# A change to a kernel

A Trainium2 kernel in Tile for eight cores. Each change is traced through the code before it is run; then its result is given, and at the end why.

## The inputs

From the reference program:

~~~python
D_MODEL = 1024
BATCH = 1
SEQ = 2048
DEPTH = 1
N_MEM = 256
HEAD_DIM = 64
SB_HEADS = 6
DSA_HEADS = 6
MEM_HEADS = 4
SB_W = SB_HEADS * HEAD_DIM
DSA_W = DSA_HEADS * HEAD_DIM
MEM_W = MEM_HEADS * HEAD_DIM
MIX_W = SB_W + DSA_W + MEM_W
KV_RANK = 128
IDX_HEADS = 8
IDX_DIM = 32
TOPK_MAX = 256
N_BUCKETS = 32
MAX_DISTANCE = 128
BLOCK_Q = 128
RMS_EPS = 1e-6
IN_SPLITS = (SB_W, SB_W, SB_W, SB_W,
             DSA_W, KV_RANK, DSA_W, IDX_HEADS * IDX_DIM, IDX_DIM, IDX_HEADS,
             MEM_W, MEM_W)
IN_COLS = sum(IN_SPLITS)
kernel_name = "hymba_sb_dsa_mem_hybrid"
_drawn_inputs = setup_float32
def setup_float32(seed: int = 0) -> dict:
    key = jax.random.key(0)
    ks = jax.random.split(key, 12)
    f32 = jnp.float32
    x = jax.random.normal(ks[0], (BATCH, SEQ, D_MODEL), f32)
    mem = jax.random.normal(ks[1], (BATCH, N_MEM, D_MODEL), f32)
    pre_norm_g = 1.0 + 0.05 * jax.random.normal(ks[2], (DEPTH, D_MODEL), f32)
    post_norm_g = 1.0 + 0.05 * jax.random.normal(ks[3], (DEPTH, D_MODEL), f32)
    w_in = jax.random.normal(ks[4], (DEPTH, D_MODEL, IN_COLS), f32) * D_MODEL ** -0.5
    w_uk = jax.random.normal(ks[5], (DEPTH, KV_RANK, DSA_HEADS, HEAD_DIM), f32) * KV_RANK ** -0.5
    w_uv = jax.random.normal(ks[6], (DEPTH, KV_RANK, DSA_HEADS, HEAD_DIM), f32) * KV_RANK ** -0.5
    kv_norm_g = 1.0 + 0.05 * jax.random.normal(ks[7], (DEPTH, KV_RANK), f32)
    w_mem_kv = jax.random.normal(ks[8], (DEPTH, D_MODEL, 2 * MEM_W), f32) * D_MODEL ** -0.5
    w_out = jax.random.normal(ks[9], (DEPTH, MIX_W, D_MODEL), f32) * MIX_W ** -0.5
    rel_bias = 0.5 * jax.random.normal(ks[10], (N_BUCKETS, DSA_HEADS), f32)
    return {"x": x, "mem": mem, "pre_norm_g": pre_norm_g, "post_norm_g": post_norm_g,
            "w_in": w_in, "w_uk": w_uk, "w_uv": w_uv, "kv_norm_g": kv_norm_g,
            "w_mem_kv": w_mem_kv, "w_out": w_out, "rel_bias": rel_bias}
def setup_float32(seed=0):
    import zlib
    import numpy as np
    out = dict(_drawn_inputs(seed))
    spreads = {}
    factors = {'kv_norm_g': 4.053}
    for name, (base, spread) in spreads.items():
        noise = np.random.default_rng([zlib.crc32(name.encode()), seed]).standard_normal(out[name].shape)
        drawn = base * np.exp(spread * noise) if base else spread * noise
        out[name] = __import__('jax').numpy.asarray(drawn.astype(out[name].dtype))
    for name, factor in factors.items():
        out[name] = (out[name] * factor).astype(out[name].dtype)
    return out
def setup_inputs():
    return {k: jnp.asarray(v).astype(jnp.bfloat16) for k, v in setup_float32(0).items()}
~~~

## The kernel

This version passes the check below. Parts that the changes do not touch are left out, as marked.

~~~python
import contextlib
import math
import numpy as np
import ml_dtypes
import concourse.bass as bass
import concourse.tile as tile
from concourse.libnrt import PhysicalAddress, get_dma_mask_from_physical, logical_to_physical_core_id
from concourse import mybir
from concourse.bass_isa import ReduceOp
from concourse.alu_op_type import AluOpType as A
AF = mybir.ActivationFunctionType
F32 = mybir.dt.float32
BF = mybir.dt.bfloat16
FH = mybir.dt.float16
FR = mybir.dt.float32r
PSUM = bass.MemoryType.PSUM
DRAM = bass.MemoryType.DRAM
ET = mybir.EngineType
D = 1024
S = 2048
NQ = 256
HD = 64
EPS = 1e-6
TOPK = 256
N_COARSE = 7
N_FINE = 10
F0 = 8
AHEAD_CARRY = 2
C_SBQ, C_SBK, C_SBV, C_SBG = 0, 384, 768, 1152
C_DQ, C_CKV, C_DG, C_IQ, C_IK, C_IW, C_MQ, C_MG = 1536, 1920, 2048, 2432, 2688, 2720, 2728, 2984
NCOL = 3240
def input_shard_spec():
    return {"w_mem_kv": (None, None, ("core_a", "core_b", "hbm"))}
def _bucket(n):
    n = np.maximum(n, 0)
    nf = np.maximum(n, 1).astype(np.float32)
    large = 16 + (np.log(nf / np.float32(16)) / np.float32(math.log(8.0)) * np.float32(16)).astype(np.int32)
    return np.where(n < 16, n, np.minimum(large, 31))
# ... lines 39 to 55 left out
    core = np.zeros((8, 128, 1024 + 32), np.float32)
# ... lines 57 to 68 left out
def kernel(tc, ins, outs):
# ... lines 70 to 81 left out
    NT = noff[16]
    pid = nc.sync.partition_id()
    evs = [0]
    def evac(out_, in_, scale=None):
        evs[0] += 1
        if evs[0] % 2:
            if scale is None:
                return nc.vector.tensor_copy(out_, in_)
            else:
                return nc.vector.tensor_scalar(out_, in_, scale, None, A.mult)
        else:
            return nc.scalar.activation(out_, in_, AF.Copy, scale=1.0 if scale is None else scale)
    def held(on, f, *args, **kw):
        one = f(*args, **kw)
        for o in on if isinstance(on, list) else [on]:
            tc.add_manual_dep(one.ins, o.ins.name, mybir.DependencyInfo(
                mybir.DependencyClass.Sync, mybir.DependencyReason.DATA), reason="held")
        return one
    stack = contextlib.ExitStack()
    with stack:
        per = stack.enter_context(tc.tile_pool(name="per", bufs=1))
        tmp = stack.enter_context(tc.tile_pool(name="tmp", bufs=2))
        rl = stack.enter_context(tc.tile_pool(name="rl", bufs=8))
        ov = stack.enter_context(tc.tile_pool(name="ov", bufs=1))
        ps = stack.enter_context(tc.tile_pool(name="ps", bufs=1, space=PSUM))
        def bank(shape, dt, nm, b):
            return ps.tile(shape, dt, name=nm, offset=2048 * b)
        MSG = 768 + 256 + 256 + 256 + 128
        com = per.tile([128, 336], BF, name="com")
        core = per.tile([128, 1056], BF, name="core")
        Qa = per.tile([128, 6, 256], BF, name="Qa")
        msgall = per.tile([128, 8, MSG], BF, name="msgall")
        qlat = per.tile([128, 6, 256], BF, name="qlat")
        mqT = per.tile([128, 2, 256], BF, name="mqT")
        gate = per.tile([128, 8, 256], BF, name="gate")
        mix = per.tile([128, 8, 256], BF, name="mix")
        iq4 = per.tile([128, 4, 8, 16], FR, name="iq4")
        identh = per.tile([128, 128], FH, name="identh")
        Wall = per.tile([128, 16, 32], FH, name="Wall")
        Dt = per.tile([128, 6, 32], BF, name="Dt")
        ones = per.tile([128, 128], BF, name="ones")
        selg = per.tile([128, 4], BF, name="selg")
        qlatF = per.tile([128, 6, 256], BF, name="qlatF")
        Ex = per.tile([128, 6, 32], BF, name="Ex")
        safe = per.tile([128, 8], F32, name="safe")
        flag = per.tile([128, 1], mybir.dt.int32, name="flag")
        zer = per.tile([128, 512], BF, name="zer")
        wuv = per.tile([128, 6, 64], BF, name="wuv")
        rstd = per.tile([128, 4], F32, name="rstd")
        po2c = per.tile([128, 2, 256], F32, name="po2c")
        rl2 = per.tile([128, 2, 256], F32, name="rl2")
        mhalf = per.tile([128, 1], F32, name="mhalf")
        kvg = per.tile([128, 2], F32, name="kvg")
        hl = per.tile([128, 1], F32, name="hl")
        preg = per.tile([128, 8], BF, name="preg")
        pregf = per.tile([128, 8], F32, name="pregf")
        kvgb = per.tile([128, 1], BF, name="kvgb")
        rb = per.tile([32, 6], BF, name="rb")
        rb31 = per.tile([32, 6], BF, name="rb31")
        rbd = per.tile([32, 6], BF, name="rbd")
        ss = per.tile([128, 4], F32, name="ss")
        css = per.tile([128, 2], F32, name="css")
        am = per.tile([128, 8], F32, name="am")
# ... lines 145 to 148 left out
        def place(nbytes):
            a = o_[0]
            o_[0] += (nbytes + 31) // 32 * 32
            return a
        O_WQ = place(32768)
        O_WK = place(14336)
        O_WI = place(4736)
        O_XKT = place(4096)
        O_XQ = place(4096)
        O_MEM = place(4096)
        O_MT = place(4096)
        O_WM = place(2048)
        O_MSG = place(3328)
        O_KT = place(1536)
        O_IK = place(1024)
        place(256)
        O_XQT = place(4096)
        O_WU = place(4096)
        O_KE = place(12288)
        O_KO = place(12288)
        O_IKA = place(8192)
        O_S = place(12288)
        O_SB = place(6144)
        O_J = place(6144)
        def ovt(shape, dt, nm, off):
            return ov.tile(shape, dt, name=nm, offset=off)
# ... lines 175 to 188 left out
        wukT = ovt([128, 3, 128], BF, "wukT", O_WU + 1536)
        KE = ovt([128, 3, 2048], BF, "KE", O_KE)
        KO = ovt([128, 3, 2048], BF, "KO", O_KO)
# ... lines 192 to 230 left out
        def normT(src, i0, xt):
            for a in range(2):
                jk = jks[a]
                nc.scalar.activation(jk[:], src[:, a, :], AF.Square, accum_out=ss[:, i0 + a:i0 + a + 1])
                ms = tmp.tile([128, 1], F32, tag="ms", name="ms")
# ... lines 236 to 246 left out
        pai_n = [2]
        def pa(early=0):
            pai[0] += 1
            b = (pai[0] % 2 if pai_n[0] == 2 else pai[0] % 3, (0, 1, 4, 5, 6, 7)[pai[0] % 6])[early]
            return bank([128, 512], F32, f"pa{pai[0]}", b)
        def nb3():
            pai[0] += 1
            return pai[0] % pai_n[0]
        def projT(xt, lhs, outp):
            for k in range(8):
                nc.tensor.matmul(outp, lhs(k), xt[:, k, :], start=(k == 0), stop=(k == 7))
# ... lines 258 to 303 left out
        held(e_kt, nc.sync.dma_start, wuk[:], ins["w_uk"][0].rearrange("r h d -> r (h d)"))
        held(e_kt, nc.sync.dma_start, wuvr[:], ins["w_uv"][0].rearrange("r h d -> r (h d)"))
        held(e_kt, nc.sync.dma_start, kvgb[:], ins["kv_norm_g"][0].rearrange("(p o) -> p o", o=1),
                          allow_slow_non_contiguous=True)
        held(e_kt, nc.sync.dma_start, wq[:, :, 1536:2048], wi[:, :, C_MQ:NCOL])
# ... lines 309 to 312 left out
        with tc.collective(replica_groups=groups,
# ... lines 314 to 324 left out
            sb_t = [ovt([128, 1024], BF, "sb0", O_SB), ovt([128, 2048], BF, "sb1", O_SB + 2048)]
            def pin(one):
                return tc.keep_in_program_order(one)
            mV = msg[:, 0:768].rearrange("p (a c) -> p a c", a=2)
# ... lines 329 to 332 left out
            def f_v(a, half):
                if half == 0:
                    vpk[a] = pa()
                pk = vpk[a]
                for k in range(4 * half, 4 * half + 4):
                    pin(nc.tensor.matmul(pk[:], xkT[:, k, a * 128:(a + 1) * 128], wk[:, k, 384:896],
                                         start=(k == 0), stop=(k == 7)))
                if half == 0:
                    return
                jk = jks[a]
                nc.scalar.activation(jk[:, 0:128], pk[:, 384:512], AF.Square, accum_out=css[:, a:a + 1])
                nc.scalar.activation(mV[:, a, :], pk[:, 0:384], AF.Copy)
                ms = tmp.tile([128, 1], F32, tag="ms", name="ms")
                nc.vector.tensor_scalar(ms[:], css[:, a:a + 1], 1.0 / 128, EPS, A.mult, A.add)
                rs = tmp.tile([128, 1], F32, tag="rs", name="rs")
                nc.gpsimd.tensor_tensor(rs[:], ms[:], mhalf[:, 0:1], A.pow)
                nc.vector.tensor_scalar(mC[:, a, :], pk[:, 384:512], rs[:], None, A.mult)
            def f_sbq(t):
                pk = pa()
                for k in range(8):
                    pin(nc.tensor.matmul(pk[:, 0:256], wq[:, k, 128 * t:128 * t + 128], xqT[:, k, :],
                                         start=(k == 0), stop=(k == 7)))
                nc.vector.tensor_scalar(Qa[0:64, 2 * t, :], pk[0:64, 0:256], 0.125, None, A.mult)
                nc.scalar.activation(Qa[64:128, 2 * t + 1, :], pk[64:128, 0:256], AF.Copy, scale=0.125)
            def f_mt(a):
                pt = bank([128, 8, 128], BF, f"ptm{a}", nb3())
                for k in range(8):
                    pin(nc.tensor.transpose(pt[:, k, :], memx[:, a, k * 128:(k + 1) * 128], ident))
                nc.scalar.activation(mT[:, :, a * 128:(a + 1) * 128], pt[:], AF.Copy)
            def f_ct():
                pt = bank([128, 8, 128], BF, "ptc", nb3())
                for a in range(2):
                    pin(nc.tensor.transpose(pt[:, a, :], mC[:, a, :], ident))
                nc.vector.tensor_copy(mCT, pt[:, 0:2, :].rearrange("p a c -> p (a c)"))
            nc.gpsimd.tensor_copy(wm[:, :, 1, :], wm[:, :, 0, :])
            def f_mk():
                pk = pa()
                for k in range(8):
                    pin(nc.tensor.matmul(pk[:, 0:256], wm[:, k, :, :].rearrange("p a c -> p (a c)"), mT[:, k, :],
                                         start=(k == 0), stop=(k == 7)))
                evac(mMT, pk[:, 0:256])
            def f_mn():
                pk = pa()
                for a in range(2):
                    for k in range(8):
                        pin(nc.tensor.matmul(pk[:, a * 64:a * 64 + 64], mT[:, k, a * 128:(a + 1) * 128],
                                             wm[:, k, 0, :], start=(k == 0), stop=(k == 7)))
                evac(msg[:, 1536:1664], pk[:, 0:128])
            fillers = [lambda: f_v(0, 0), lambda: f_v(0, 1), lambda: f_v(1, 0), lambda: f_v(1, 1),
                       lambda: f_mt(0), lambda: f_mt(1), lambda: f_sbq(0), lambda: f_sbq(1), lambda: f_sbq(2),
                       f_ct, f_mk, f_mn]
            pdi = [0]
            batches = []
            for ci, (qt, kc) in enumerate(((0, 0), (0, 1), (1, 0), (1, 1), (1, 2), (1, 3))):
                for gb in range(2):
                    gs = []
                    for r in range(4):
                        g = qt * 8 + gb * 4 + r
                        lim = min(512, 128 * (g + 1) - 512 * kc)
                        if lim > 0:
                            gs.append((g, r, lim))
                    if gs:
                        batches.append((ci, qt, kc, gb, gs))
            def dots(b):
                ci, qt, kc, gb, gs = b
                rts = []
                for g, r, lim in gs:
                    pdi[0] += 1
                    pd = bank([128, 512], F32, f"pd{pdi[0]}", 4 + pdi[0] % 4)
                    rhs = ikall[32 * r:32 * r + 32, 2 * kc:2 * kc + 2, :].rearrange("p a k -> p (a k)")
                    pin(nc.tensor.matmul(
                        pd[:, 0:lim], iq4[32 * r:32 * r + 32, g // 4, :, :].rearrange("p h q -> p (h q)"),
                        rhs[:, 0:lim], start=True, stop=True, tile_position=(32 * r, 0)))
                    rt = rl.tile([128, 512], FH, tag="rt", name="rt")
                    if pdi[0] % 5 in (0, 2):
                        nc.vector.tensor_scalar(rt[:, 0:lim], pd[:, 0:lim], 0.0, None, A.max)
                    else:
                        nc.scalar.activation(rt[:, 0:lim], pd[:, 0:lim], AF.Relu)
                    rts.append((g, r, lim, rt))
                return rts
            cur = {}
            last_sev = [None]
            def heads(b, rts, end):
                ci, qt, kc, gb, gs = b
                full = 128 * (8 * qt + 1) >= 512 * (kc + 1)
                if ci not in cur:
                    cur[ci] = bank([128, 512], F32, f"sps{ci}", 2 + ci % 2)
                    if not full:
                        pin(nc.tensor.matmul(cur[ci][:], zer[:, 0:128], zer[:, 0:512], start=True, stop=False,
                                             skip_group_check=True))
                sps = cur[ci]
                for g, r, lim, rt in rts:
                    pin(nc.tensor.matmul(sps[32 * r:32 * r + 32, 0:lim], Wall[:, g, :], rt[:, 0:lim],
                                         start=(full and gb == 0), stop=False, skip_group_check=True,
                                         tile_position=(0, 32 * r)))
                if not end:
# ... lines 429 to 435 left out
                else:
                    nc.scalar.activation(dst, sps[:], AF.Copy)
                dsb = sb_t[qt][:, kc * 512:kc * 512 + 512]
                if ci < 4:
                    nc.gpsimd.tensor_copy(dsb, dst)
                else:
                    nc.scalar.activation(dsb, dst, AF.Copy)
            prev = None
            for bi, b in enumerate(batches):
# ... lines 445 to 448 left out
                if fillers:
                    fillers.pop(0)()
            heads(prev[0], prev[1], True)
            for f in fillers:
# ... lines 453 to 455 left out
        def KQ(h):
            return (KE if h % 2 == 0 else KO), h // 2, 64 * (h % 2)
        def Vk(j, c0, c1):
            return msgall[:, j // 2, (j % 2) * 384 + c0:(j % 2) * 384 + c1]
        with tc.issue_after(last_sev[0].ins):
            nc.vector.tensor_copy(kvg[:, 0:1], kvgb[:])
            nc.vector.tensor_scalar(kvg[:, 1:2], kvg[:, 0:1], 0.125, None, A.mult)
            nc.vector.tensor_scalar(wuv[:].rearrange("p h d -> p (h d)"), wuvr[:], kvg[:, 0:1], None, A.mult)
        sm = per.tile([128, 64], F32, name="sm")
        sc = iter(range(64))
        def col():
            i = next(sc)
            return sm[:, i:i + 1]
        L = [1024, 2048]
# ... lines 470 to 478 left out
        def step(q, src, m, width, last):
            nc.vector.tensor_scalar(junk[q][:], src, m, 0.0, A.is_ge, A.add, accum_out=cnt[q])
            nc.vector.tensor_scalar(stp[q], cnt[q], float(TOPK), 1.0 if last else 0.5, A.is_ge, A.subtract)
            return nc.vector.scalar_tensor_tensor(m, stp[q], width, m, A.mult, A.add)
        wid = per.tile([128, 2, N_COARSE], F32, name="wid")
        for q in range(2):
            for i in range(N_COARSE):
                nc.vector.tensor_scalar(wid[:, q, i:i + 1], W[q], 0.5 ** i, None, A.mult)
            nc.vector.tensor_scalar(hw[q], W[q], 0.5 ** N_COARSE + 0.5 ** 8.9, None, A.mult)
            nc.vector.reciprocal(rhw[q], hw[q])
        for q in range(2):
            for it in range(N_COARSE):
                step(q, sb_t[q][:], mid[q], wid[:, q, it:it + 1], False)
            nc.vector.scalar_tensor_tensor(nb[q], mid[q], -1.0, rhw[q], A.mult, A.mult)
            nc.vector.tensor_scalar(nb[q], nb[q], 1.0, None, A.add)
        def sharpen(q):
            return nc.scalar.activation(sh_t[q][:], s_t[q][:], AF.Relu, scale=rhw[q], bias=nb[q])
        def fine(q, it):
            return step(q, sh_t[q][:], midf[q], 0.5 ** it, it == N_FINE - 1)
        def pin(one):
            return tc.keep_in_program_order(one)
        groups_j = [[j] for j in range(8)] + [[8, 9], [10, 11, 12], [13, 14, 15]]
        SP = ovt([128, 6, NT], BF, "SP", O_WK)
        last_sp = []
        fill = []
        def add_proj(c0, done):
            st = {}
            def one(k):
                if k == 0:
                    st["pk"] = pa()
                pin(nc.tensor.matmul(st["pk"][:, 0:256], wq[:, k, c0:c0 + 128], xqT[:, k, :],
                                     start=(k == 0), stop=(k == 7)))
                if k == 7:
                    done(st["pk"])
            for k in range(8):
                fill.append(lambda k=k: one(k))
        dqs = {}
        def dq_done(t):
            def done(pk):
                dqs[t] = tmp.tile([128, 256], BF, tag=f"dq{t}", name="dq")
                nc.scalar.activation(dqs[t][:], pk[:, 0:256], AF.Copy)
            return done
        def wuk_t():
            pt = bank([128, 8, 128], BF, "ptu", nb3())
            for t in range(3):
                pin(nc.tensor.transpose(pt[:, t, :], wuk[:, t * 128:(t + 1) * 128], ident))
            nc.scalar.activation(wukT[:], pt[:, 0:3, :], AF.Copy)
        def ql(t):
            for e in range(2):
                pq = pa()
                pin(nc.tensor.matmul(pq[:, 0:256], wukT[64 * e:64 * e + 64, t, :], dqs[t][64 * e:64 * e + 64, :],
                                     start=True, stop=True))
                nc.scalar.activation(qlat[:, 2 * t + e, :], pq[:, 0:256], AF.Copy, scale=kvg[:, 1:2])
        def mq_done(t):
            return lambda pk: nc.scalar.activation(mqT[:, t, :], pk[:, 0:256], AF.Copy, scale=0.125)
        def g_done(t):
            return lambda pk: nc.scalar.activation(gate[:, t, :], pk[:, 0:256], AF.Copy)
        fill.append(wuk_t)
        for t in range(3):
            add_proj(768 + 128 * t, dq_done(t))
        for t in range(2):
            add_proj(1536 + 128 * t, mq_done(t))
        for t in range(3):
            fill.append(lambda t=t: ql(t))
        fill.append(lambda: bound_squares())
        def gate_proj(t):
            c0 = 384 + 128 * t if t < 3 else (1152 + 128 * (t - 3) if t < 6 else 1792 + 128 * (t - 6))
            add_proj(c0, g_done(t))
        for t in (6, 7, 0, 1):
            gate_proj(t)
        sqs = ovt([128, 3072], BF, "sqs", O_MEM)
        pg_ = {}
        def bound_squares():
            nc.gpsimd.tensor_tensor(sqs[:, 0:1536], qlat[:].rearrange("p h q -> p (h q)"),
                                    qlat[:].rearrange("p h q -> p (h q)"), A.mult)
            nc.gpsimd.tensor_tensor(sqs[:, 1536:2048], mqT[:].rearrange("p h q -> p (h q)"),
                                    mqT[:].rearrange("p h q -> p (h q)"), A.mult)
            nc.gpsimd.tensor_tensor(sqs[0:64, 2048:3072].rearrange("p (h m) -> p h m", h=4),
                                    msgall[0:64, 0:4, 1280:1536], msgall[0:64, 0:4, 1280:1536], A.mult)
        def bound_sums(i0):
            if i0 == 0:
                pg_[0] = bank([128, 512], F32, "pbound", 7)
            pb = pg_[0]
            for i in range(i0, i0 + 4):
                rows = 128 if i < 16 else 64
                c, w = (i, 1) if i < 12 else ((12 + 2 * (i - 12), 2) if i < 16 else (i + 4, 1))
                r = selg[0:rows, 0:1] if i < 12 else (selg[0:rows, 1:3] if i < 16 else selg[0:rows, 3:4])
                pin(nc.tensor.matmul(pb[:, c:c + w], sqs[0:rows, 128 * i:128 * i + 128], r, start=True, stop=True))
            if i0 < 20:
                return
            bj = tmp.tile([128, 28], F32, tag="bj", name="bj")
            with tc.issue_after(last_f0[0].ins):
                nc.vector.tensor_scalar(bj[:], pb[:, 0:28], 1.0, 0.0, A.is_gt, A.add, accum_out=safe[:, 1:2])
            bad = tmp.tile([128, 1], BF, tag="bad", name="bad")
            nc.vector.scalar_tensor_tensor(bad[:], safe[:, 0:1], 4.0, safe[:, 1:2], A.is_gt, A.add)
            pg_[1] = bad
        def bound_flags():
            pb = pg_[0]
            pin(nc.tensor.matmul(pb[:, 64:65], ones[:], pg_[1][:], start=True, stop=True))
            nc.vector.tensor_scalar(safe[:, 2:3], pb[:, 64:65], 0.5, None, A.is_lt)
            last_flag[0] = nc.vector.tensor_scalar(flag[:], pb[:, 64:65], 0.5, None, A.is_gt)
        for n in range(6):
            fill.insert(len(fill) - 22 + 2 * n, lambda n=n: bound_sums(4 * n))
        fill.insert(len(fill) - 4, lambda: bound_flags())
        nfill = len(fill)
        total = 3 * len(groups_j)
        u = 0
        last_flag, last_f0, last_mul = [None], [None], [None]
        pcs = [bank([128, 2, 256], F32, f"pc{e}", 3 - e) for e in range(2)]
        pos = {0: (2, 0), 2: (3, 0), 1: (0, 0), 3: (1, 0), 4: (2, 1), 5: (0, 1)}
        started = set()
        def carry_sums(j0, j1):
            for j in range(j0, j1):
                n, o = nn[j], noff[j]
                for h in range(6):
                    c, s_ = pos[h]
                    pin(nc.tensor.matmul(pcs[h % 2][32 * c:32 * c + 32, s_, 16 * j:256], ejb[:, 16 - j:48 - j],
                                         SP[:, h, o:o + n], start=(c not in started), stop=False,
                                         skip_group_check=True, tile_position=(0, 32 * c)))
                    started.add(c)
        last_sh = [None]
        sh_at = {21: 0, 25: 1}
        sums_at = {11: (0, 2), 14: (2, 3), 17: (3, 4), 20: (4, 5), 23: (5, 6), 26: (6, 8), 29: (8, 10)}
        for grp in groups_j:
            o, w = noff[grp[0]], sum(nn[j] for j in grp)
            for t in range(3):
                pz = bank([128, 2, 256], F32, f"pza{u}", 4 + u % 3)
                u += 1
                for e in range(2):
                    h = 2 * t + e
                    K, tt, r = KQ(h)
                    for j in grp:
                        x = noff[j] - o
                        pin(nc.tensor.matmul(pz[:, e, x:x + nn[j]], K[:, tt, j * 128:(j + 1) * 128],
                                             Qa[:, h, 16 * j:256], start=(e == 0 and j == grp[0]), stop=(e == 1),
                                             skip_group_check=True))
                with tc.issue_after(last_sh[0].ins) if last_sh[0] else contextlib.nullcontext():
                    last_sp.append(nc.scalar.activation(SP[:, 2 * t:2 * t + 2, o:o + w], pz[:, :, 0:w], AF.Softplus))
                if u in sh_at:
                    with tc.issue_after(last_sp[-1].ins):
                        last_sh[0] = sharpen(sh_at[u])
                    if sh_at[u] == 0:
                        for it in range(F0):
                            last_f0[0] = fine(0, it)
                if u in sums_at:
                    carry_sums(*sums_at[u])
                while fill and len(fill) > nfill * (total - u) // total:
                    fill.pop(0)()
            for j in grp:
                oj = noff[j]
                last_mul[0] = nc.gpsimd.tensor_tensor(SP[:, :, oj:oj + 16], SP[:, :, oj:oj + 16],
                                        sb01.unsqueeze(1).broadcast_to([128, 6, 16]), A.mult)
        tc_after = contextlib.ExitStack()
        for one in last_sp[-4:]:
            tc_after.enter_context(tc.issue_after(one.ins))
        with tc_after:
            while fill:
                fill.pop(0)()
            pm_ = ovt([128, 2, 4, 256], BF, "pm_", O_S)
            def mem_logits(m):
                pl = bank([128, 4, 256], F32, f"plm{m}", 4 + 2 * m)
                for h in range(4):
                    r = 64 * (h % 2)
                    pin(nc.tensor.matmul(pl[:, 2 * (h % 2) + h // 2, :],
                                         msgall[r:r + 64, h, 1280 + m * 128:1280 + m * 128 + 128],
                                         mqT[r:r + 64, h // 2, :], start=True, stop=True, skip_group_check=True))
                return lambda: nc.scalar.activation(pm_[:, m, :, :], pl[:], AF.Exp, scale=safe[:, 2:3])
            def mem_values():
                po2 = bank([128, 2, 256], F32, "po2", 2)
                ls2 = bank([128, 2, 256], F32, "ls2", 3)
                sto = set()
                for m in range(2):
                    for h in range(4):
                        e = h % 2
                        vv = msgall[:, 4 + h, 1536 + m * 64:1536 + m * 64 + 64]
                        pin(nc.tensor.matmul(po2[64 * e:64 * e + 64, h // 2, :], vv,
                                             pm_[:, m, 2 * (h % 2) + h // 2, :],
                                             start=(e not in sto), stop=False, skip_group_check=True))
                        pin(nc.tensor.matmul(ls2[64 * e:64 * e + 64, h // 2, :], ones[:, 0:64],
                                             pm_[:, m, 2 * (h % 2) + h // 2, :],
                                             start=(e not in sto), stop=False, skip_group_check=True))
                        sto.add(e)
                nc.scalar.activation(po2c[:], po2[:], AF.Copy)
                nc.scalar.activation(rl2[:], ls2[:], AF.Copy)
            pm_exp = [mem_logits(1), mem_logits(0)]
            with tc.issue_after(last_sp[-1].ins):
                last_pm = nc.scalar.activation(Ex[:], Dt[:], AF.Exp, scale=safe[:, 2:3])
            carry_sums(10, 16)
            with tc.issue_after(last_mul[0].ins):
                nc.gpsimd.tensor_scalar(qlatF[:], qlat[:], safe[:, 2:3], None, A.mult)
            late = {}
            for t in (2, 3, 4, 5):
                add_proj(640 if t == 2 else 1152 + 128 * (t - 3), lambda pk, t=t: late.update({t: pk}))
            while fill:
                fill.pop(0)()
            with tc.issue_after(last_flag[0].ins):
                for it in range(F0, N_FINE):
                    fine(0, it)
                for it in range(AHEAD_CARRY):
                    last_s = fine(1, it)
            for h in (0, 1, 2, 3, 4, 5):
                c, s = pos[h]
                sl = slice(32 * c, 32 * c + 32)
                if h % 2:
                    with tc.issue_after(last_pm.ins):
                        last_th = nc.scalar.activation(Qa[sl, h, :], pcs[1][sl, s, :], AF.Copy)
                else:
                    with tc.issue_after(last_s.ins):
                        last_q = nc.vector.tensor_copy(Qa[sl, h, :], pcs[0][sl, s, :])
            for f in (lambda: g_done(2)(late[2]), pm_exp[1], lambda: g_done(3)(late[3]), pm_exp[0],
                      lambda: g_done(4)(late[4]), lambda: g_done(5)(late[5])):
                with tc.issue_after(last_th.ins):
                    last_th = f()
            for it in range(AHEAD_CARRY, N_FINE):
                with tc.issue_after(last_q.ins):
                    last_s = fine(1, it)
            maskT = ovt([128, 16, 256], BF, "maskT", O_XQT)
            for q in range(2):
                bits = nc.vector.tensor_scalar(junk[q][:], sh_t[q][:], midf[q], None, A.is_ge)
            def masks(q):
                for b in range(q + 1):
                    pm = bank([128, 8, 128], BF, f"pm{q}{b}", 2 + (q + b) % 2)
                    for jj in range(8):
                        j = b * 8 + jj
                        pin(nc.tensor.transpose(pm[:, jj, :], junk[q][:, j * 128:(j + 1) * 128], ident))
                    for e in range(2):
                        dst = maskT[:, b * 8:b * 8 + 8, q * 128 + 64 * e:q * 128 + 64 * e + 64] \
                            .rearrange("p j (r c) -> p j r c", c=16)
                        src = pm[:].rearrange("p j (r e c) -> p j r e c", e=2, c=16)[:, :, :, e, :]
                        if b == 0:
                            nc.vector.tensor_copy(dst, src)
                        else:
                            nc.scalar.activation(dst, src, AF.Copy)
            u = 0
            for gi, grp in enumerate(groups_j):
                o, w = noff[grp[0]], sum(nn[j] for j in grp)
                for t in range(3):
                    pz = bank([128, 2, 256], F32, f"pzb{u}", 4 + u % 4)
                    u += 1
                    for e in range(2):
                        h = 2 * t + e
                        K, tt, r = KQ(h)
                        for j in grp:
                            x = noff[j] - o
                            pin(nc.tensor.matmul(pz[:, e, x:x + nn[j]], K[:, tt, j * 128:(j + 1) * 128],
                                                 Qa[:, h, 16 * j:256], start=(e == 0 and j == grp[0]), stop=False,
                                                 skip_group_check=True))
                    pin(nc.tensor.matmul(pz[:, :, 0:w], tri, SP[:, 2 * t:2 * t + 2, o:o + w], start=False,
                                         stop=True, skip_group_check=True))
                    nc.scalar.activation(SP[:, 2 * t:2 * t + 2, o:o + w], pz[:, :, 0:w], AF.Exp)
                for j in grp:
                    oj = noff[j]
# ... lines 731 to 734 left out
                if gi == 4:
                    tg = ovt([128, 8, 256], F32, "tg", O_IKA)
                    for q in range(2):
                        qs4 = slice(4 * q, 4 * q + 4)
                        with tc.issue_after(last_th.ins):
                            nc.scalar.activation(tg[:, qs4, :], gate[:, qs4, :], AF.Tanh, scale=0.5)
                        nc.gpsimd.tensor_tensor(tg[:, qs4, :], tg[:, qs4, :], gate[:, qs4, :], A.mult)
                        nc.gpsimd.tensor_tensor(gate[:, qs4, :], tg[:, qs4, :], gate[:, qs4, :], A.add)
            with tc.issue_after(bits.ins):
                nc.vector.reciprocal(rl2[:], rl2[:])
            nc.gpsimd.tensor_scalar(rl2[:], rl2[:], 0.5, None, A.mult)
            nc.gpsimd.tensor_tensor(rl2[:], rl2[:], gate[:, 6:8, :], A.mult)
            po = bank([128, 3, 256], F32, "po", 0)
            stp_ = set()
            def sb_values(j0, j1):
                for j in range(j0, j1):
                    n, o = nn[j], noff[j]
                    for t in range(3):
                        for e in range(2):
                            h = 2 * t + e
                            key = (t // 2, e)
                            pin(nc.tensor.matmul(po[64 * e:64 * e + 64, t, 16 * j:256], Vk(j, 64 * h, 64 * h + 64),
                                                 SP[:, h, o:o + n], start=(key not in stp_), stop=False,
                                                 skip_group_check=True))
                            stp_.add(key)
            PP = ovt([128, 6, NT], BF, "PP", O_WQ)
            def span(q, j):
                c0, c1 = max(16 * j, 128 * q), 128 * q + 128
                return c0 - 128 * q, slice(c0, c1), slice(noff[j] + c0 - 16 * j, noff[j] + c1 - 16 * j)
            pvs, lss, pys, stl = {}, {}, {}, {0: set(), 1: set()}
            EM = ovt([128, 16, 6, 32], BF, "EM", O_IKA)
            def masked(j):
                n, o = nn[j], noff[j]
                w = min(32, n)
                mk = maskT[:, j, 16 * j:256]
                nc.gpsimd.tensor_tensor(EM[:, j, :, 0:w], Ex[:, :, 0:w],
                                        mk[:, 0:w].unsqueeze(1).broadcast_to([128, 6, w]), A.mult)
                if n > w:
                    nc.vector.tensor_tensor(PP[:, :, o + w:o + n], PP[:, :, o + w:o + n],
                                            mk[:, w:n].unsqueeze(1).broadcast_to([128, 6, n - w]), A.mult)
                return nc.vector.tensor_tensor(PP[:, :, o:o + w], PP[:, :, o:o + w], EM[:, j, :, 0:w], A.mult)
            def values(q, j0, j1):
                if q not in pvs:
                    pvs[q] = bank([128, 6, 128], F32, f"pv{q}", 2 + 4 * q)
                for j in range(j0, j1):
                    x, cs, sl = span(q, j)
                    cN = msgall[:, j // 2, 768 + (j % 2) * 128:768 + (j % 2) * 128 + 128]
                    for h0, h1 in ((0, 4), (4, 6)):
                        pin(nc.tensor.matmul(pvs[q][:, h0:h1, x:128], cN, PP[:, h0:h1, sl], start=(j == 0),
                                             stop=(j == 8 * q + 7), skip_group_check=True))
            d_steps = {0: lambda: masks(0), 1: lambda: sb_values(0, 2), 2: lambda: masks(1),
                       3: lambda: sb_values(2, 4), 4: lambda: sb_values(4, 6), 5: lambda: sb_values(6, 8),
                       6: lambda: sb_values(8, 10), 7: lambda: values(0, 0, 3), 8: lambda: values(0, 3, 5),
                       10: lambda: values(0, 5, 8)}
            u = 0
            for gi, grp in enumerate(groups_j):
                o, w = noff[grp[0]], sum(nn[j] for j in grp)
                for i in range(3):
                    pl = bank([128, 2, 256], F32, f"pl{u}", 4 + u % 4)
                    u += 1
                    for j in grp:
                        x, n = noff[j] - o, nn[j]
                        cT = msgall[:, j // 2, 1024 + (j % 2) * 128:1024 + (j % 2) * 128 + 128]
                        pin(nc.tensor.matmul(pl[:, :, x:x + n], cT, qlatF[:, 2 * i:2 * i + 2, 16 * j:256],
                                             start=(j == grp[0]), stop=True, skip_group_check=True))
                    nc.scalar.activation(PP[:, 2 * i:2 * i + 2, o:o + w], pl[:, :, 0:w], AF.Exp)
                if gi in d_steps:
                    d_steps[gi]()
# ... lines 803 to 808 left out
            wo = ovt([128, 8, 1024], BF, "wo", O_MEM)
            nc.sync.dma_start(wo[:], ins["w_out"][0].rearrange("(k p) c -> p k c", p=128))
            postg = ovt([128, 1024], BF, "postg", O_WQ + 26112)
            nc.sync.dma_start(postg[:], ins["post_norm_g"][0:1, :].partition_broadcast(128))
            xq2 = ovt([128, 2, 1024], BF, "xq2", O_WQ + 28160)
            nc.sync.dma_start(xq2[:], xs[:, bass.ds(pid, 1), :].rearrange("(a p) e d -> p a (e d)", p=128))
            yb = ovt([128, 2, 1024], BF, "yb", O_SB)
            nc.gpsimd.tensor_scalar(postg[:], postg[:], 32.0, None, A.mult)
            T0, T1, T2, T3 = [ovt([128, 6, 256], F32, f"T{i}", O_WK + 6144 * i) for i in range(4)]
            pms = ovt([128, 2, 4, 256], BF, "pms", O_J)
            U = ovt([128, 16, 6, 256], BF, "U", O_KE)
            need = nc.values_load(flag[0:1, 0:1], engines=[ET.Pool, ET.PE, ET.DVE, ET.Activation, ET.SP], min_val=0, max_val=1)
            with tc.If(need != 0):
                fl4 = [t[:].rearrange("p h q -> p (h q)")[:, 0:1024] for t in (T0, T1, T2, T3)]
                for m in range(2):
                    pl = bank([128, 4, 256], F32, f"pls{m}", 4 + 2 * m)
                    for h in range(4):
                        r = 64 * (h % 2)
                        nc.tensor.matmul(pl[:, 2 * (h % 2) + h // 2, :],
                                         msgall[r:r + 64, h, 1280 + m * 128:1280 + m * 128 + 128],
                                         mqT[r:r + 64, h // 2, :], start=True, stop=True, skip_group_check=True)
                    nc.vector.tensor_copy(fl4[m], pl[:].rearrange("p h q -> p (h q)"))
                    nc.gpsimd.partition_all_reduce(fl4[2 + m], fl4[m], channels=128, reduce_op=ReduceOp.max)
                nc.vector.tensor_tensor(fl4[2], fl4[2], fl4[3], A.max)
                for m in range(2):
                    nc.vector.tensor_tensor(fl4[m], fl4[m], fl4[2], A.subtract)
                    nc.scalar.activation(pms[:, m, :, :].rearrange("p h q -> p (h q)"), fl4[m], AF.Exp)
                po2 = bank([128, 2, 256], F32, "po2s", 4)
                ls2 = bank([128, 2, 256], F32, "ls2s", 5)
                sto = set()
                for m in range(2):
                    for h in range(4):
                        e = h % 2
                        vv = msgall[:, 4 + h, 1536 + m * 64:1536 + m * 64 + 64]
                        for dst, lhs in ((po2, vv), (ls2, ones[:, 0:64])):
                            nc.tensor.matmul(dst[64 * e:64 * e + 64, h // 2, :], lhs,
                                             pms[:, m, 2 * (h % 2) + h // 2, :], start=(e not in sto), stop=False,
                                             skip_group_check=True)
                        sto.add(e)
                nc.vector.tensor_copy(po2c[:], po2[:])
# ... lines 849 to 851 left out
                nc.vector.memset(maskT[:, 8:16, 0:128], 0.0)
                plx = [bank([128, 2, 256], F32, f"plx{i}", 4 + i) for i in range(3)]
                def slow_logits(jj, a, last):
                    cT = msgall[:, jj, 1024 + a * 128:1024 + a * 128 + 128] if last else \
                        msgall[:, bass.ds(jj, 1), 1024 + a * 128:1024 + a * 128 + 128].rearrange("p o k -> p (o k)")
                    w = 16 if last and a else 32
                    c0 = jj * 32 + 16 * a
                    for i in range(3):
                        nc.tensor.matmul(plx[i][:], cT, qlat[:, 2 * i:2 * i + 2, :], start=True, stop=False,
                                         skip_group_check=True)
                        nc.tensor.matmul(plx[i][:, :, c0:c0 + w] if last else plx[i][:, :, bass.ds(c0, w)], ident,
                                         Dt[:, 2 * i:2 * i + 2, 0:w], start=False, stop=True, skip_group_check=True)
                def maxima(jj, a, last=False):
                    mk = maskT[:, 2 * jj + a, :] if last else \
                        maskT[:, bass.ds(2 * jj + a, 1), :].rearrange("p o q -> p (o q)")
                    slow_logits(jj, a, last)
                    nc.vector.tensor_scalar(T3[:, 0, :], mk, 1e30, 1e30, A.mult, A.subtract)
                    for i in range(3):
                        nc.vector.tensor_tensor(T0[:, 2 * i:2 * i + 2, :], plx[i][:],
                                                mk.unsqueeze(1).broadcast_to([128, 2, 256]), A.mult)
                    nc.vector.tensor_tensor(T0[:], T0[:], T3[:, 0:1, :].broadcast_to([128, 6, 256]), A.add)
                    nc.gpsimd.partition_all_reduce(T1[:], T0[:], channels=128, reduce_op=ReduceOp.max)
                    nc.vector.tensor_tensor(T2[:], T2[:], T1[:], A.max)
                def weights(jj, a, last=False):
                    slow_logits(jj, a, last)
                    for i in range(3):
                        nc.vector.tensor_tensor(T0[:, 2 * i:2 * i + 2, :], plx[i][:], T2[:, 2 * i:2 * i + 2, :],
                                                A.subtract)
                    nc.vector.tensor_scalar(T0[:], T0[:], 0.0, None, A.min)
                    dst = U[:, 2 * jj + a, :, :] if last else \
                        U[:, bass.ds(2 * jj + a, 1), :, :].rearrange("p o h q -> p (o h) q")
                    nc.scalar.activation(dst, T0[:], AF.Exp)
                for part in (maxima, weights):
                    with tc.For_i(0, 7) as jj:
                        for a in range(2):
                            part(jj, a)
# ... lines 888 to 893 left out
            def sums(q, j0, j1):
                if q not in lss:
                    lss[q] = bank([128, 3, 128], F32, f"lsum{q}", 4 + q)
                for j in range(j0, j1):
                    x, cs, sl = span(q, j)
                    for t in range(3):
                        for e in range(2):
                            pin(nc.tensor.matmul(lss[q][64 * e:64 * e + 64, t, x:128], ones[:, 0:64], PP[:, 2 * t + e, sl],
                                                 start=(e not in stl[q]), stop=False, skip_group_check=True))
                            stl[q].add(e)
            def project(q, ks):
                if q not in pys:
                    pys[q] = [bank([128, 512], F32, f"py{q}{c}", 2 * q + c) for c in range(2)]
                for c in range(2):
                    for k in ks:
                        pin(nc.tensor.matmul(pys[q][c][:], mix[:, k, 128 * q:128 * q + 128],
                                             wo[:, k, c * 512:(c + 1) * 512], start=(k == 0), stop=(k == 5)))
            def inverse(q):
                gl = ovt([128, 3, 128], F32, f"gl{q}", O_WK + 4096 * q)
                nc.vector.reciprocal(gl[:], lss[q][:])
                nc.vector.scalar_tensor_tensor(gl[:], gl[:], 0.5, gate[:, 3:6, 128 * q:128 * q + 128], A.mult, A.mult)
                return gl
            def up(q, gl):
                ol = ovt([128, 6, 128], BF, f"ol{q}", O_WK + 4096 * q + 2048)
                nc.scalar.activation(ol[:, 0:4, :], pvs[q][:, 0:4, :], AF.Copy)
                nc.vector.tensor_copy(ol[:, 4:6, :], pvs[q][:, 4:6, :])
                pd = bank([128, 3, 128], F32, f"pdo{q}", 2 + 2 * q)
                for t in range(3):
                    for e in range(2):
                        pin(nc.tensor.matmul(pd[64 * e:64 * e + 64, t, :], wuv[:, 2 * t + e, :], ol[:, 2 * t + e, :],
                                             start=True, stop=True, skip_group_check=True))
                nc.vector.tensor_tensor(mix[:, 3:6, 128 * q:128 * q + 128], pd[:], gl[:], A.mult)
            def finish(q):
                jk = ovt([128, 1024], BF, f"jko{q}", O_J + 2048 * q)
                s1 = tmp.tile([128, 2], F32, tag="s1", name="s1")
# ... lines 929 to 931 left out
                s1b = tmp.tile([128, 1], F32, tag="s1b", name="s1b")
                nc.vector.scalar_tensor_tensor(s1b[:], s1[:, 0:1], EPS * D, s1[:, 1:2], A.add, A.add)
                s2 = tmp.tile([128, 1], F32, tag="rs", name="s2")
# ... lines 935 to 941 left out
            def send(cc, q):
                for arm in tc.SwitchCoreId([ET.Pool], n=128):
                    rank = arm.logical % 8
                    phys = [logical_to_physical_core_id(arm.logical - rank + r, arm.node_id_4, trn_type="TRN2")
                            for r in range(8)]
                    to = PhysicalAddress.from_phys(phys[0])
                    cc.remote_dma(yall[:, q, rank, :], yb[:, q, :], remote_sem=cc.sems[q], pid=to.pnc,
                                  routing_id=to.rid, dma_engine_mask=get_dma_mask_from_physical(arm.pa.phys, phys[0]))
                    if rank == 0:
                        cc.wait_inc(cc.sems[q], sum(bin(get_dma_mask_from_physical(p, phys[0])).count("1")
                                                    for p in phys), acquire=[yall[:, q, :, :]])
            def store(q):
                with tc.If(pid == 0):
                    nc.sync.dma_start(out[0, q * 1024:(q + 1) * 1024, :].rearrange("(p r) d -> p r d", r=8),
                                      yall[:, q, :, :])
# ... lines 957 to 984 left out
~~~

## The check

Each version is built for the chip and then run in the instruction-level simulator with its race detector on. The run must end, and the outputs must be finite and agree with the reference within bounds. A version can fail by a data race, a semaphore race, a deadlock, NaN or inf, wrong values, a read of memory that it has not written, or a refusal by the build. The simulator fills memory that was never written with NaN and refuses most reads of bytes that still belong to an earlier tile. Tile gives a tile its slot at its first write; tiles of one tag take their slots in the order in which the code first writes them, while other ready work may be reordered; a deadlock over slots is found when the kernel is built. The race detector takes semaphore waits and drains, with what follows from them, as order. Queue order serves between TensorE's matmuls and transposes, except in the row-tile case below; on another engine it does not order a compute instruction's write after an earlier compute instruction's read, whatever the distance. It also counts as data races, when nothing orders them, two engines on one PSUM bank and 32-partition quadrant, reads included; two matmuls from different row tiles of one tiling mode into one bank and quadrant; and two Pool instructions in which different Q7 cores both read or both write the same 16 partitions, the cores being counted from each operand's start partition. A wait on an engine's compute instruction covers its earlier compute instructions. Most reads of SBUF or PSUM bytes last written under another tensor's name are refused, padding included.

## Change 1, to the kernel above

~~~diff
--- before.py
+++ after.py
@@ -524,11 +524,11 @@
                 pin(nc.tensor.transpose(pt[:, t, :], wuk[:, t * 128:(t + 1) * 128], ident))
             nc.scalar.activation(wukT[:], pt[:, 0:3, :], AF.Copy)
         def ql(t):
+            pq = bank([128, 2, 256], F32, f"pq{t}", 7)
             for e in range(2):
-                pq = pa()
-                pin(nc.tensor.matmul(pq[:, 0:256], wukT[64 * e:64 * e + 64, t, :], dqs[t][64 * e:64 * e + 64, :],
-                                     start=True, stop=True))
-                nc.scalar.activation(qlat[:, 2 * t + e, :], pq[:, 0:256], AF.Copy, scale=kvg[:, 1:2])
+                pin(nc.tensor.matmul(pq[:, e, :], wukT[64 * e:64 * e + 64, t, :], dqs[t][64 * e:64 * e + 64, :],
+                                     start=(e == 0), stop=True, skip_group_check=True))
+            nc.scalar.activation(qlat[:, 2 * t:2 * t + 2, :], pq[:], AF.Copy, scale=kvg[:, 1:2])
         def mq_done(t):
             return lambda pk: nc.scalar.activation(mqT[:, t, :], pk[:, 0:256], AF.Copy, scale=0.125)
         def g_done(t):
@@ -539,7 +539,7 @@
         for t in range(2):
             add_proj(1536 + 128 * t, mq_done(t))
         for t in range(3):
-            fill.append(lambda t=t: ql(t))
+            fill.insert(len(fill) - 10 + 5 * t, lambda t=t: ql(t))
         fill.append(lambda: bound_squares())
         def gate_proj(t):
             c0 = 384 + 128 * t if t < 3 else (1152 + 128 * (t - 3) if t < 6 else 1792 + 128 * (t - 6))
@@ -578,8 +578,7 @@
             nc.vector.tensor_scalar(safe[:, 2:3], pb[:, 64:65], 0.5, None, A.is_lt)
             last_flag[0] = nc.vector.tensor_scalar(flag[:], pb[:, 64:65], 0.5, None, A.is_gt)
         for n in range(6):
-            fill.insert(len(fill) - 22 + 2 * n, lambda n=n: bound_sums(4 * n))
-        fill.insert(len(fill) - 4, lambda: bound_flags())
+            fill.insert(len(fill) - 12 + 2 * n, lambda n=n: bound_sums(4 * n))
         nfill = len(fill)
         total = 3 * len(groups_j)
         u = 0
@@ -598,7 +597,7 @@
                     started.add(c)
         last_sh = [None]
         sh_at = {21: 0, 25: 1}
-        sums_at = {11: (0, 2), 14: (2, 3), 17: (3, 4), 20: (4, 5), 23: (5, 6), 26: (6, 8), 29: (8, 10)}
+        sums_at = {11: (0, 2), 14: (2, 3), 17: (3, 4), 20: (4, 5), 24: (5, 6), 28: (6, 8)}
         for grp in groups_j:
             o, w = noff[grp[0]], sum(nn[j] for j in grp)
             for t in range(3):
@@ -660,14 +659,18 @@
                         sto.add(e)
                 nc.scalar.activation(po2c[:], po2[:], AF.Copy)
                 nc.scalar.activation(rl2[:], ls2[:], AF.Copy)
-            pm_exp = [mem_logits(1), mem_logits(0)]
-            with tc.issue_after(last_sp[-1].ins):
-                last_pm = nc.scalar.activation(Ex[:], Dt[:], AF.Exp, scale=safe[:, 2:3])
-            carry_sums(10, 16)
-            with tc.issue_after(last_mul[0].ins):
-                nc.gpsimd.tensor_scalar(qlatF[:], qlat[:], safe[:, 2:3], None, A.mult)
+            carry_sums(8, 16)
             late = {}
             for t in (2, 3, 4, 5):
+                if t == 3:
+                    while fill:
+                        fill.pop(0)()
+                    bound_flags()
+                    pm_exp = [mem_logits(1), mem_logits(0)]
+                    with tc.issue_after(last_sp[-1].ins):
+                        last_pm = nc.scalar.activation(Ex[:], Dt[:], AF.Exp, scale=safe[:, 2:3])
+                    with tc.issue_after(last_mul[0].ins):
+                        nc.gpsimd.tensor_scalar(qlatF[:], qlat[:], safe[:, 2:3], None, A.mult)
                 add_proj(640 if t == 2 else 1152 + 128 * (t - 3), lambda pk, t=t: late.update({t: pk}))
             while fill:
                 fill.pop(0)()
~~~

### Trace

**Step 1. Hunks in order.**
- `ql(t)`: two `pa()` tiles per t (banks 0/1) become one `pq{t}` tile, [128, 2, 256] F32, in bank 7. Two matmuls fill it, and one ScalarE copy evacuates it into `qlat[:, 2t:2t+2, :]`.
- `ql` placement: `append` becomes `insert(len(fill) - 10 + 5 * t, ...)`.
- `bound_sums`: insertion offset goes from -22 to -12, and the `bound_flags` insertion is removed.
- `sums_at`: (5,6) moves to u=24, (6,8) to u=28, and (8,10) goes.
- After the loop: `carry_sums(8, 16)`. `bound_flags()`, `mem_logits`, `Ex` and `qlatF` move inside the `late` loop at t == 3, behind a drain of `fill` that is added there.

**Step 2. Size and legality of `pq`.** 2·256·4 = 2048 bytes, exactly one bank at offset 2048·7. Each matmul writes 256 fp32 columns. The copy reads [128, 512] fp32 from PSUM and writes a contiguous [128, 2, 256] bf16 block of `qlat`; `kvg[:, 1:2]` is a [128, 1] scale. All of this is legal.

**Step 3. Accumulation flags in `pq`.** e=0 has `start=True` and clears the bank's bits in all four quadrants (M = 128), then writes columns 0–255. e=1 has `start=False` on columns 256–511, whose bits are clear, so it overwrites. No stale sum results, provided the two land in issue order.

**Step 4. Which row tiles do the two matmuls use?** The operands are `wukT[64 * e:64 * e + 64, t, :]` and `dqs[t][64 * e:64 * e + 64, :]`.
- For t=0, e=0: K = 64, partitions 0–63, row tile 0.
- For t=0, e=1: K = 64, partitions 64–127, row tile 64.
- The row position must match where the operands start, so no default can put both on one row tile.

The mode is the same for both: 64 rows by 128 columns. Both outputs are `pq[:, e, :]`, partitions 0–127 of bank 7. They are therefore two different row tiles of one tiling mode, in one bank and in all four quadrants.

**Step 5. Does anything order the two?** Between them stands only `pin`, which is `tc.keep_in_program_order`, an issue order on the TensorE queue. The single `activation` comes after both, so no evacuation and no semaphore wait separates them. Both inputs come from `wukT` and `dqs[t]`, each written whole by one instruction long before, so e=1 has no extra producer to wait on. Tile takes queue order between TensorE instructions that write one tile and adds no wait there; row tiles are the exception it leaves to the author.

The Trainium skill's PSUM page says that two TensorE writes from different row tiles of one mode into one bank and quadrant collide: an error with 4 or more fp32 columns per matmul, wrong sums with 1 or 2. Here each matmul has 256 columns. The check counts the same pair as a data race.

**Step 6. Was this avoided before?** The removed line `pq = pa()` stood inside the `e` loop, and each `pa()` advances `pai[0]`, so with `pai_n` at 2 e=0 and e=1 went to banks 0 and 1 alternately. `mem_logits` shows the same care: its index `2 * (h % 2) + h // 2` puts row tile 0 (h = 0, 2) in the first bank of `pl` and row tile 64 (h = 1, 3) in the second. `dots` gives each `tile_position=(32 * r, 0)` its own bank `4 + pdi[0] % 4`. The new `ql` loses this separation.

**Step 7. Does the race recur?** t=1 (bank 7, `pq1`) and t=2 (`pq2`) have the same form. Between t's, the copy's read of `pq0` must end before `pq1` takes the slot, so only the pair inside each t is open. That gives three pairs, on every schedule.

**Step 8. Order of the fill list.** `wuk_t` is at 0, dq0 at 1–8, dq1 at 9–16, dq2 at 17–24, mq0 at 25–32, mq1 at 33–40: length 41.
- `ql(0)` goes to index 31, `ql(1)` to 42-10+5 = 37, `ql(2)` to 43-10+10 = 43, the end.
- All dq copies end by index 24, so `dqs[t]` exists.
- `ql(0)` falls inside mq0's accumulation, which sits in a `pa` bank while `pq0` is in bank 7; its `start` clears only bank 7.
- `bound_squares` is at 44, after `ql(2)` and after mq1's k=7, so `qlat` and `mqT` are written.

With four gates the length is 77. The sums go to 65, 68, 71, 74, 77, 80, and the list has 83 entries. `bound_sums(20)` needs `last_f0[0]`, set at u=21. The popping rule allows 83·1//33 = 2 left at u=32, so index 80 is popped there, after u=21. That closes.

**Step 9. Other users of bank 7.** `pza` uses `4 + u % 3`, banks 4–6. `pbound` follows `pq2` in bank 7. `plm1` takes banks 6–7 and is written after `bound_flags`, whose readers must end first. No cycle appears: `bound_flags` needs `bad`, which needs the fine steps on VectorE, and these follow `sharpen(0)`.

**Step 10. Carry coverage.** (0,2), (2,3), (3,4), (4,5), (5,6), (6,8), then (8,16): every j once, in order. `started` is unchanged.

**Step 11. The `late` loop.** At t=2 eight steps are added; at t == 3 the drain runs them, then flags, logits, `Ex` and `qlatF`. `safe[:, 2:3]` is written in `bound_flags` before the reads by `Ex` and `qlatF`, and `last_flag[0]` is set before its `issue_after`. The third late tile waits for `late[2]`'s copy, which hangs on `last_th`, then `last_pm`, then `bound_flags`, all earlier in TensorE order. There is no cycle. The six removed `pa()` calls are an even number, so with two banks the parity is kept.

**Step 12. Weighing.** The moved schedule closes everywhere it was traced. The fault is in `ql`: row tiles 0 and 64 write all quadrants of bank 7 with nothing but queue order between them. It is certain on every schedule and does not depend on data. Values in the simulator might still be right, but the race detector should report the pair. A data race is forecast.

Verdict before the run: it fails with a data race (chance of passing: 6 in 100).

### Result

The version failed with a data race.

~~~text
concourse.bass_interp.WorkerRaceCondition: Worker process crashed during simulation: 1 (exit code 1), 2 (exit code 1), 3 (exit code 1), 4 (exit code 1), 5 (exit code 1), 6 (exit code 1), 7 (exit code 1), 8 (exit code 1)
Worker 1 raised bass_rust.PsumBankConflict: PSUM bank conflict (core 0): PE WRITE(pq0_979) and the earlier PE WRITE(pq0_979) both use PSUM bank 7, partitions 0-31, and nothing orders them: the earlier instruction is PE instruction #676 and engine PE is only synchronized with PE instructions through #622. PSUM collision: two Tensor Engine matmuls from different row tiles (stationary operands at SBUF partitions 0 and 64, tiling mode 64x128) write the same PSUM bank quadrant (partitions 0-127 and 0-127) without ordering. The PE array runs different row tiles of one tiling mode concurrently; on tr [cut]
Prior Instruction I-980 :  PE Matmult out=[dt.float32@pq0_979_set:[[512, 128], [1, 256]]] in=[dt.bfloat16@dq_897_set:[[256, 64], [1, 256]], dt.bfloat16@wukT_160_set:[[384, 64], [1, 128]]] start_tensor_calc=True stop_tensor_calc=True tile_size=(64, 128) tile_position=(0, 0) ldweights=False  layer=timed_kernel
Current Instruction I-981 :  PE Matmult out=[dt.float32@pq0_979_set+256:[[512, 128], [1, 256]]] in=[dt.bfloat16@dq_897_set+16384:[[256, 64], [1, 256]], dt.bfloat16@wukT_160_set+24576:[[384, 64], [1, 128]]] start_tensor_calc=False stop_tensor_calc=True tile_size=(64, 128) tile_position=(64, 0) ldweights=False  update:S[PE_88]+=2 layer=timed_kernel
Prior Instruction Traceback:
File "kernel.py", line 625, in kernel
fill.pop(0)()
File "kernel.py", line 542, in <lambda>
fill.insert(len(fill) - 10 + 5 * t, lambda t=t: ql(t))
File "kernel.py", line 529, in ql
pin(nc.tensor.matmul(pq[:, e, :], wukT[64 * e:64 * e + 64, t, :], dqs[t][64 * e:64 * e + 64, :],
~~~

## Trying a fix

Steps 4 to 7 found this fault. Matmults I-980 and I-981 are e=0 and e=1 of `ql(0)`: `tile_position` (0, 0) and (64, 0), both into `pq0_979` in bank 7, PE being synchronized only through #622. The repair must give each row tile its own bank while keeping one tile and one copy per t.

~~~diff
--- before.py
+++ after.py
@@ -525,9 +525,9 @@
             nc.scalar.activation(wukT[:], pt[:, 0:3, :], AF.Copy)
         def ql(t):
-            pq = bank([128, 2, 256], F32, f"pq{t}", 7)
+            pq = bank([128, 2, 512], F32, f"pq{t}", 6)
             for e in range(2):
-                pin(nc.tensor.matmul(pq[:, e, :], wukT[64 * e:64 * e + 64, t, :], dqs[t][64 * e:64 * e + 64, :],
-                                     start=(e == 0), stop=True, skip_group_check=True))
-            nc.scalar.activation(qlat[:, 2 * t:2 * t + 2, :], pq[:], AF.Copy, scale=kvg[:, 1:2])
+                pin(nc.tensor.matmul(pq[:, e, 0:256], wukT[64 * e:64 * e + 64, t, :], dqs[t][64 * e:64 * e + 64, :],
+                                     start=True, stop=True, skip_group_check=True))
+            nc.scalar.activation(qlat[:, 2 * t:2 * t + 2, :], pq[:, :, 0:256], AF.Copy, scale=kvg[:, 1:2])
         def mq_done(t):
             return lambda pk: nc.scalar.activation(mqT[:, t, :], pk[:, 0:256], AF.Copy, scale=0.125)
~~~

The tile now takes 4096 bytes, banks 6 and 7: row tile 0 writes bank 6, row tile 64 bank 7, each with its own `start`. The copy skips the unwritten halves. Bank 6 is shared with every third `pza`, so each waits for the other's evacuation; those copies depend only on earlier TensorE work, so no cycle appears. `pa` parity is untouched. The risk left is a fault in the moved flags or late projections that this race hid. Chance of passing: 86 in 100.

The patched version passed the check.

The run confirms the separation, untried on a chip. It cures the fault: the row tiles write banks 6 and 7. It gives up `pq`'s independence of bank 6, so it waits there on `pza` copies. "must give each row tile its own bank" is too strong: a wait between the matmuls could serve. "depend only on earlier TensorE work" is false: `ql`'s copy reads `kvg[:, 1:2]` from VectorE, and later Softplus copies follow `sharpen`.

## Why change 1 failed

The deciding rule, in the Trainium skill's PSUM page, is that two TensorE writes from different row tiles of one mode must not meet unordered in one bank and quadrant; disjoint columns do not help. The skill measured error 1004 at 4 or more fp32 columns per matmul, and these have 256, so a chip would be harmed too.

The trace in hindsight. Steps 4 and 5 decided it, and the run bears out both. The fill indices of step 8 recount as 31, 37 and 43, with 83 entries and index 80 popped at u=32.

The simulation of the failing version started, so its build found no slot cycle, which supports steps 9 and 11; what follows the race was not reached there. The patched version leaves the late loop, the fill positions, the bound offsets and the `sums_at` table as change 1 set them, and it passed in the simulator. Step 9's account of the banks holds for the failing version; in the patched version `pq` shares bank 6 with `pza` as well.

To carry over. When two matmuls of one tiling mode whose stationary operands start at different partitions are merged into one PSUM tile, check that their row tiles write different banks or quadrants, or that something stronger than issue order, such as an evacuation between them, separates them.
